# A change to a kernel

A Trainium2 kernel in Tile. Each change is traced through the code before it is run; then its result is given, and at the end why.

## The inputs

From the reference program:

~~~python
D_MODEL = 1024
BATCH = 1
SEQ = 2048
DEPTH = 1
DEC_BATCH = 1
DEC_SEQ = 32
PAST_LEN = 512
CHUNK = 64
WINDOW = 128
WIN_CHUNKS = WINDOW // CHUNK
BAND = (WIN_CHUNKS + 1) * CHUNK
HEAD_DIM = 64
ATTN_WIDTH = D_MODEL // 2
N_Q_HEADS = ATTN_WIDTH // HEAD_DIM
N_KV_HEADS = 2
GROUP = N_Q_HEADS // N_KV_HEADS
GLA_WIDTH = D_MODEL - ATTN_WIDTH
GLA_HEADS = 4
GLA_DV = GLA_WIDTH // GLA_HEADS
GLA_DK = GLA_DV // 2
GLA_LOWRANK = 16
GLA_TAU = 16.0
D_FF = 4 * D_MODEL
EPS = 1e-6
IN_SIZES = (N_Q_HEADS * HEAD_DIM,
            N_KV_HEADS * HEAD_DIM,
            N_KV_HEADS * HEAD_DIM,
            GLA_HEADS * GLA_DK,
            GLA_HEADS * GLA_DK,
            GLA_HEADS * GLA_DV,
            GLA_WIDTH,
            GLA_LOWRANK)
N_IN = sum(IN_SIZES)
IN_SPLITS = [sum(IN_SIZES[:i + 1]) for i in range(len(IN_SIZES) - 1)]
kernel_name = "hybrid_swa_sink_gla_stream_step"
_drawn_inputs = setup_inputs
def setup_inputs(seed: int = 0) -> dict:
    key = jax.random.key(seed)
    ks = jax.random.split(key, 20)
    f32 = jnp.float32
    nrm = lambda k, shape, s=1.0: jax.random.normal(k, shape, f32) * s
    return {
        "x_prompt": nrm(ks[0], (BATCH, SEQ, D_MODEL)),
        "x_sample": nrm(ks[1], (DEC_BATCH, DEC_SEQ, D_MODEL)),
        "cache_k": nrm(ks[2], (DEPTH, DEC_BATCH, WINDOW, N_KV_HEADS, HEAD_DIM)),
        "cache_v": nrm(ks[3], (DEPTH, DEC_BATCH, WINDOW, N_KV_HEADS, HEAD_DIM)),
        "state_gla": nrm(ks[4], (DEPTH, DEC_BATCH, GLA_HEADS, GLA_DK, GLA_DV)),
        "g_mix": 1.0 + nrm(ks[5], (DEPTH, D_MODEL), 0.02),
        "w_in": nrm(ks[6], (DEPTH, D_MODEL, N_IN), D_MODEL ** -0.5),
        "w_alpha": nrm(ks[7], (DEPTH, GLA_LOWRANK, GLA_HEADS * GLA_DK), GLA_LOWRANK ** -0.5),
        "b_alpha": nrm(ks[8], (DEPTH, GLA_HEADS * GLA_DK), 0.1),
        "g_q": 1.0 + nrm(ks[9], (DEPTH, HEAD_DIM), 0.02),
        "g_k": 1.0 + nrm(ks[10], (DEPTH, HEAD_DIM), 0.02),
        "sinks": nrm(ks[11], (DEPTH, N_Q_HEADS), 0.5),
        "g_gla_out": 1.0 + nrm(ks[12], (DEPTH, GLA_DV), 0.02),
        "w_out": nrm(ks[13], (DEPTH, D_MODEL, D_MODEL), D_MODEL ** -0.5),
        "g_ffn": 1.0 + nrm(ks[14], (DEPTH, D_MODEL), 0.02),
        "w_up": nrm(ks[15], (DEPTH, D_MODEL, D_FF), D_MODEL ** -0.5),
        "w_down": nrm(ks[16], (DEPTH, D_FF, D_MODEL), D_FF ** -0.5),
    }
def setup_inputs(seed=0):
    import zlib
    import numpy as np
    out = dict(_drawn_inputs(seed))
    spreads = {}
    factors = {'g_q': 199.083, 'sinks': 200.0, 'g_gla_out': 60.176, 'g_ffn': 9.937}
    for name, (base, spread) in spreads.items():
        noise = np.random.default_rng([zlib.crc32(name.encode()), seed]).standard_normal(out[name].shape)
        drawn = base * np.exp(spread * noise) if base else spread * noise
        out[name] = __import__('jax').numpy.asarray(drawn.astype(out[name].dtype))
    for name, factor in factors.items():
        out[name] = (out[name] * factor).astype(out[name].dtype)
    return out
~~~

## The kernel

This version passes the check below. Parts that the changes do not touch are left out, as marked.

~~~python
from contextlib import ExitStack
import numpy as np
import concourse.bass as bass
import concourse.tile as tile
from concourse import mybir
from concourse._compat import with_exitstack
F32 = mybir.dt.float32
F32R = mybir.dt.float32r
I32 = mybir.dt.int32
AF = mybir.ActivationFunctionType
ALU = mybir.AluOpType
AX = mybir.AxisListType
PSUM = bass.MemoryType.PSUM
DRAM = bass.MemoryType.DRAM
NOSYNC = mybir.DependencyInfo(mybir.DependencyClass.NoSync, mybir.DependencyReason.DATA)
P = 128
# ... lines 17 to 19 left out
NS = 32
EPS = 1e-6
LEVELS = (64, 32, 16, 8, 4, 2, 1)
class Builder:
    def __init__(self, ctx, tc, a, o, nt=NT, ffn=True):
# ... lines 25 to 27 left out
        self.V, self.S, self.G, self.T, self.Q = nc.vector, nc.scalar, nc.gpsimd, nc.tensor, nc.sync
# ... lines 29 to 36 left out
        tiles = list(range(nt)) + [nt]
# ... lines 38 to 48 left out
    def rows(self, t):
        return NS if t == self.nt else P
# ... lines 51 to 64 left out
        return self.psm.tile([P, 512], F32, tag="mm", name=name)
    def ps_s(self, name):
        return self.pss.tile([P, 512], F32, tag="s2", name=name)
# ... lines 68 to 72 left out
    def mm(self, out, lhsT, rhs, start, stop):
        n = 1
        for d in rhs.shape[1:]:
            n *= d
        m = 1
        for d in lhsT.shape[1:]:
            m *= d
        if rhs.dtype == F32R:
            ns = max(n / 2.4 + 2.5, 0.835 * m)
        else:
            ns = 4 * n / 2.4 + 5
            if m <= 64:
                ns /= 2
        self._pe(self.T.matmul(out, lhsT, rhs, start=start, stop=stop), ns)
    def tr(self, out, in_):
        r = in_.shape[0]
        self._pe(self.T.transpose(out=out, in_=in_, identity=self.ident[:r, :r]), 109)
    def table(self, *args, **kw):
        ins = self.S.activation(*args, **kw)
        if self.last_table is not None:
            self.tc.add_manual_dep(ins.ins, self.last_table.ins.name, NOSYNC, reason="table order")
        self.last_table = ins
    def spawn(self, gen, delay=0):
        task = [self.clock + delay, self.seq, gen]
        self.seq += 1
        self.tasks.append(task)
        return task
# ... lines 100 to 129 left out
        V = self.V
# ... lines 131 to 134 left out
        V.tensor_scalar(out=yi, in0=ms.bitcast(I32), scalar1=1, scalar2=None, op0=ALU.logical_shift_right)
        V.tensor_scalar(out=yi, in0=yi, scalar1=-1, scalar2=0x5F3759DF, op0=ALU.mult, op1=ALU.add)
        for _ in range(3):
# ... lines 138 to 141 left out
    def rms(self, xt, sq, r, name):
        ss = self.small.tile([P, 1], F32, tag="ss", name=f"ss_{name}")[:r]
        self.S.activation(sq[:r], xt[:r], AF.Square, accum_out=ss)
        self.V.tensor_scalar(out=ss, in0=ss, scalar1=1.0 / D, scalar2=EPS, op0=ALU.mult, op1=ALU.add)
        return self.rsqrt(ss, r, 1, name)
    def split_weight(self, src, hi, lo, hi_eng="act", lo_eng="pool", parts=1):
        k, c = src.shape[1], src.shape[2]
        tile_ = self.io_tile("stage")[:, : k * c].rearrange("p (k c) -> p k c", k=k)
# ... lines 150 to 159 left out
    def cols_pair(self, w, c0, name, engs=(("act", "pool"), ("act", "pool")), k0=0, nk=KB):
# ... lines 161 to 166 left out
    def wide_pairs(self, w, c0, name, engs=(("act", "pool"), ("act", "pool")), parts=range(2)):
        return [self.cols_pair(w, c0, f"{name}{j}", engs, 4 * j, 4) for j in parts]
    def rows_pair(self, w, k0, name, engs=(("act", "pool"), ("act", "pool"))):
# ... lines 170 to 174 left out
    def attention_phase(self):
        tc, a, V, S, G, Q = self.tc, self.a, self.V, self.S, self.G, self.Q
        nt = self.nt
        w_in = a["w_in"].rearrange("(k p) n -> p k n", p=P)
        with ExitStack() as ctx:
            wx = ctx.enter_context(tc.tile_pool(name="wx1a", bufs=1))
            wk = ctx.enter_context(tc.tile_pool(name="wk1a", bufs=2))
# ... lines 182 to 192 left out
            def front(t, xT=None):
# ... lines 194 to 201 left out
                h, l, off = nT[t]
# ... lines 203 to 217 left out
            def store(t):
                r = self.rows(t)
                h, l, off = nT[t]
# ... lines 221 to 253 left out
            def token_gemm(ps, t, w):
                h, l, off = nT[t]
                ts = slice(off, off + self.rows(t))
                self.gemm_wide(ps, lambda kb: h[:, kb, ts], lambda kb: l[:, kb, ts], w)
            def project_q(t):
                r = self.rows(t)
                rs = self.rstd[:r, t : t + 1]
                qk = wk.tile([P, 5, 2, 64], F32, tag="qk", name=f"qk_{t}", bufs=3)
                sq = self.io_tile(f"sq_{t}")[:, :640].rearrange("p (j v d) -> p j v d", j=5, v=2)
# ... lines 263 to 268 left out
            def project_kv(t, qk, sq):
                r = self.rows(t)
                rs = self.rstd[:r, t : t + 1]
                ps = self.ps_m(f"zkv_{t}")[:r, :272]
                token_gemm(ps, t, [[x[:, 4 * j : 4 * j + 4, :] for x in wkv] for j in range(2)])
                pk = ps[:, 0:P].rearrange("p (v d) -> p v d", v=2)
# ... lines 275 to 280 left out
                ss = self.small.tile([P, 10], F32, tag="ssqk", name=f"ssqk_{t}")[:r]
# ... lines 282 to 311 left out
            def transposed_qk(t, qk, kn, ca):
# ... lines 313 to 316 left out
                pk = self.ps_s(f"kTp_{t}")
# ... lines 318 to 323 left out
            def attend_sample(qk, kn, v, ca):
                ck = wk.tile([P, P], F32, tag="ck", name="ck", bufs=1)
                cv = wk.tile([P, P], F32, tag="cv", name="cv", bufs=1)
# ... lines 327 to 330 left out
                pt, pk = transposed_qk(nt, qk, kn, ca)
# ... lines 332 to 336 left out
                pk = self.ps_s("ckT")[:, :P]
# ... lines 338 to 344 left out
                for kvh in range(2):
                    hp = slice(kvh * 64, kvh * 64 + 64)
# ... lines 347 to 357 left out
                pa = self.ps_s("pa_s").rearrange("p (v m) -> p v m", v=4)
# ... lines 359 to 368 left out
                for kvh in range(2):
                    cs, us = slice(kvh * 64, kvh * 64 + 64), slice(kvh * P, kvh * P + P)
# ... lines 371 to 375 left out
            def attend(t, qk, kn, v, ca):
                yield 8500
                pt, pk = transposed_qk(t, qk, kn, ca)
# ... lines 379 to 384 left out
                for ch in range(2):
                    for kvh in range(2):
                        hp, cs = slice(kvh * 64, kvh * 64 + 64), slice(kvh * 64, kvh * 64 + 64)
# ... lines 388 to 398 left out
                for ch in range(2):
                    if t == 0:
                        parts.append([(vb[:, 0], 0, 64)] if ch == 0 else [(v, 0, P)])
                        k0 = P
                    elif ch == 0:
                        parts.append([(st[t - 1][1], 0, P), (vb[:, 0], P, 64)])
                        k0 = 0
                    else:
                        parts.append([(v, 64, P), (st[t - 1][2][:, 1], 0, 64)])
                        k0 = 64
                    n = sum(p[2] for p in parts[ch])
                    Pt = wk.tile([P, 4, 192], F32, tag="P", name=f"P_{t}_{ch}", bufs=4)
                    Pc.append(Pt)
                    sps = [self.ps_s(f"S_{t}_{ch}_{kvh}").rearrange("p (j k) -> p j k", j=2)[:, :, :n] for kvh in range(2)]
                    for jp in range(2):
                        for kvh in range(2):
                            hp = slice(kvh * 64, kvh * 64 + 64)
                            self.mm(
                                sps[kvh][:, jp], qT[hp, ch, 2 * jp : 2 * jp + 2, :].rearrange("p j t -> p (j t)"),
                                kW[hp, k0 : k0 + n], True, True,
                            )
                    for kvh in range(2):
                        sp = sps[kvh]
                        us = slice(2 * kvh, 2 * kvh + 2)
                        V.reduce_max(mx[:, ch, us], sp, axis=AX.X)
                        V.scalar_tensor_tensor(
                            out=negm[:, ch, us], in0=mx[:, ch, us], scalar=-0.125, in1=nsnk[:, us], op0=ALU.mult, op1=ALU.min
                        )
                        for jp in range(2):
                            u = 2 * kvh + jp
                            S.activation(
                                Pt[:, u, :n], sp[:, jp], AF.Exp, bias=negm[:, ch, u : u + 1], scale=0.125,
                                accum_out=rsum[:, ch, u : u + 1],
                            )
                    rd = softmax_tail(rsum[:, ch], negm[:, ch], snk, 4, f"{t}_{ch}")
                    Pb = wk.tile([P, 2, 2, 64], F32, tag="Pb", name=f"Pb_{t}_{ch}", bufs=4)
                    Pbs.append(Pb)
                    for _, a0, m in parts[ch]:
                        src, rb = Pt[:, :, a0 : a0 + m], rd.unsqueeze(2).broadcast_to([P, 4, m])
                        dst = src if m == P else Pb.rearrange("p jp v k -> p v jp k")
                        if m == 64:
                            src, rb = (x.rearrange("p (v jp) k -> p v jp k", v=2) for x in (src, rb))
                        (G if ch == 0 else V).tensor_tensor(out=dst, in0=src, in1=rb, op=ALU.mult)
                    yield 3000
                yield 2000
                o = self.ps_s(f"O_{t}").rearrange("p (j t) -> p j t", j=4)
                for ch in range(2):
                    ops = []
                    for vt, a0, m in parts[ch]:
                        pp = self.ps_s(f"pT_{t}_{ch}_{m}")
                        if m == P:
                            for u in range(4):
                                self.tr(pp[:, u * P : (u + 1) * P], Pc[ch][:, u, a0 : a0 + m])
                            pT = wk.tile([P, 512], F32, tag="pA", name=f"pS_{t}_{ch}_{m}")
                        else:
                            for jp in range(2):
                                self.tr(pp[:, jp * P : (jp + 1) * P], Pbs[ch][:, jp].rearrange("p v k -> p (v k)"))
                            pT = wk.tile([P, 256], F32, tag="pB", name=f"pS_{t}_{ch}_{m}")
                        S.activation(pT, pp[:, : 4 * m], AF.Copy)
                        ops.append((vt, m, pT))
                    yield 3500
                    tc_ = slice(ch * 64, ch * 64 + 64)
                    last = len(ops) - 1
                    for i, (vt, m, pT) in enumerate(ops):
                        if m == 64:
                            self.mm(o[:, :, tc_], vt, pT, i == 0, i == last)
                            continue
                        for kvh in range(2):
                            cs = slice(kvh * 64, kvh * 64 + 64)
                            self.mm(o[cs, :, tc_], vt[:, cs], pT[:, kvh * 256 : (kvh + 1) * 256], i == 0, i == last)
                aT = self.mid.tile([P, 4, P], F32, tag="mo", name=f"aT_{t}", bufs=2)
                S.activation(aT, o, AF.Copy)
                Q.dma_start(self.mixT[t][:, 0:4, :], aT)
            VB = [c.tile([P, 2, P], F32, tag=f"VB{i}", name=f"VB{i}") for i in range(4)]
            for x in VB:
                G.memset(x, 0.0)
            z = {}
            for i, t in enumerate(order):
# ... lines 477 to 491 left out
                self.spawn(attend_sample(*z.pop(t)) if t == nt else attend(t, *z.pop(t)))
# ... lines 493 to 501 left out
            self.dec0 = self.spawn(self.decay(0))
            self.gla_toks = {0: self.gla_tokens(0, self.halves[0])}
            (nh, nl), N, _ = self.gla_toks[0]
            self.head0 = [
                self.gla_cols(w, p, f"z{x}_0_{p}", lambda kb: nh[:, kb, :N], lambda kb: nl[:, kb, :N], N)
                for w, p, x in ((self.wqg, 0, "q"), (self.wqg, 1, "q"), (self.wkg, 0, "k"))
# ... lines 508 to 510 left out
    def load_gla_consts(self):
        a, c, Q, V = self.a, self.mid, self.Q, self.V
        ct = lambda shape, name, dt=F32: c.tile(shape, dt, tag=name, name=name, bufs=1)
        masks, d0 = ct([P, 7, 32], "masks", I32), ct([P, 288], "d0")
        wal, bal = ct([16, 256], "wal"), self.bal
        one, ones = ct([P, 1], "one"), ct([P, 2], "ones")
        with self.tc.issue_after(self.weights_in):
            Q.dma_start(wal, a["w_alpha"])
            Q.dma_start(d0, a["resets"])
            Q.dma_start(masks, a["masks"])
        V.memset(one, 1.0)
        V.memset(ones, 0.0)
        V.memset(ones[:64, 0:1], 1.0)
        V.memset(ones[64:, 1:2], 1.0)
        self.gla_consts = masks, d0, wal, bal, one, ones
    def prepare_gla(self, part):
        w_in = self.a["w_in"].rearrange("(k p) n -> p k n", p=P)
        if part == 0:
            self.wqg = self.cols_pair(w_in, 768, "wqg", self.GLA_ENG)
            self.wkg = self.cols_pair(w_in, 1024, "wkg", self.GLA_ENG)
            self.wvg = self.wide_pairs(w_in, 1280, "wvg", self.GLA_ENG, (0,))
        else:
            self.wvg += self.wide_pairs(w_in, 1280, "wvg", self.GLA_ENG, (1,))
    def gla_tokens(self, h, tiles):
        pair = self.tok_pair(f"nTb_{h}", 288)
        rb = self.mid.tile([P, 288], F32, tag="rb", name=f"rb_{h}")
        off = 0
        for t in tiles:
            r = self.rows(t)
            for x, src in zip(pair, self.nTd[t]):
                self.Q.dma_start(x[:, :, off : off + r].bitcast(F32), src)
            self.Q.dma_start(rb[:, off : off + r], self.rsd[t].rearrange("r o -> o r").broadcast_to([P, r]))
            off += r
        return pair, off, rb
    def gla_cols(self, wt, p, name, rh, rl, N):
        ps = self.ps_m(name)[:, :N]
        cols = slice(p * P, (p + 1) * P)
        self.gemm(ps, lambda kb: wt[0][:, kb, cols], lambda kb: wt[1][:, kb, cols], rh, rl)
        return ps
    def decay(self, h, tail=None):
        V, S, Q = self.V, self.S, self.Q
        _, d0, wal, bal, one, _ = self.gla_consts
        tiles = self.halves[h]
        N = sum(self.rows(t) for t in tiles)
        resets = d0 if h == 0 else d0[:, NS:]
        tmp = self.io_tile(f"la_{h}")
        la, ca = tmp[:, :576].rearrange("p (q t) -> p q t", q=2), tmp[:16, 576:864]
        off = 0
        for t in tiles:
            Q.dma_start(ca[:, off : off + self.rows(t)], self.cad[t])
            off += self.rows(t)
        yield 5000 + 4000 * (h == 0)
        cc = self.cc[h] = self.mid.tile([P, 2, 288], F32, tag="cc", name=f"cc_{h}")
        for p in range(2):
            ps = self.ps_s(f"la_{h}_{p}")[:, :N]
            self.mm(ps, wal[:, p * P : (p + 1) * P], ca[:, :N], True, True)
            S.activation(la[:, p, :N], ps, AF.Abs, bias=bal[:, p : p + 1])
            V.tensor_scalar(out=cc[:, p, :N], in0=ps, scalar1=bal[:, p : p + 1], scalar2=0.0, op0=ALU.add, op1=ALU.min)
        self.table(la[:, :, :N], la[:, :, :N], AF.Exp, scale=-1.0)
        self.table(la[:, :, :N], la[:, :, :N], AF.Ln, bias=one)
        if tail:
            tail(h)
        V.tensor_tensor(out=la[:, :, :N], in0=cc[:, :, :N], in1=la[:, :, :N], op=ALU.subtract)
        for p in range(2):
            V.tensor_tensor_scan(
                out=cc[:, p, :N], data0=resets, data1=la[:, p, :N], initial=0.0, op0=ALU.mult, op1=ALU.add
            )
    def gla_phase(self):
        tc, a, V, S, G, Q = self.tc, self.a, self.V, self.S, self.G, self.Q
        nt = self.nt
        with ExitStack() as ctx:
            wk = ctx.enter_context(tc.tile_pool(name="wk1b", bufs=2))
            c = ctx.enter_context(tc.tile_pool(name="c1b", bufs=1))
            masks, d0, wal, bal, one, ones = self.gla_consts
            ggla = c.tile([P, P], F32, tag="ggla", name="ggla")
# ... lines 586 to 601 stand in the diff
                    self._resume(glas[n])
            def gates(h):
                for t in halves[h]:
                    r = self.rows(t)
                    reach(len(gs) - 5, 4)
                    g = gs[t] = wk.tile([P, 512], F32, tag="g", name=f"g_{t}", bufs=5)
                    Q.dma_start(g[:r], self.rgd[t])
                    self.table(g[:r], g[:r], AF.Silu)
                    gv = g[:r].rearrange("p (h v) -> p h v", h=4)
                    G.tensor_tensor(out=gv, in0=gv, in1=ggla[:r].unsqueeze(1).broadcast_to([r, 4, P]), op=ALU.mult)
            def project(h):
# ... lines 613 to 640 stand in the diff
                    self.gemm_wide(ps, lambda kb: nh[:, kb, ts], lambda kb: nl[:, kb, ts], wvg)
                    reach(len(vs) - 3, 3)
                    vs[t] = self.io_tile(f"v_{t}")
                    S.activation(vs[t][:r, :512], ps, AF.Copy, scale=self.rstd[:r, t : t + 1])
                    vready.add(t)
                    if h == len(halves) - 1 and i == len(tiles) - 1:
                        self.prepare_ffn(2)
                    if i == 2:
# ... lines 649 to 655 stand in the diff
            def after(n, s):
                for _ in range(60):
                    if n < 0 or stage[n] >= s:
# ... lines 659 to 676 stand in the diff
                self.table(ec[:, :, :L], cv, AF.Exp, scale=1.0 / 16)
                if not first:
                    Qc = wk.tile([P, 2, P], F32, tag="Qc", name=f"Qc_{t}", bufs=3)
# ... lines 680 to 717 stand in the diff
                AT = wk.tile([P, 4, P], F32, tag="AT", name=f"AT_{t}")
                ps = self.ps_s(f"dg_{t}")
                for p in range(2):
                    for t0 in range(0, L, 64):
                        r = slice(t0, min(t0 + 64, L))
                        self.mm(ps[r, 2 * p : 2 * p + 2], qk[:, p, r], ones, True, True)
                dg = self.small.tile([P, 4], F32, tag="dg", name=f"dg_{t}")
                V.tensor_copy(dg[:L], ps[:L, :4])
                for hd in range(4):
                    S.activation(AT[:L, hd, :L], self.ident[:L, :L], AF.Copy, scale=dg[:L, hd : hd + 1])
                stage[n] = 1
                yield 4000
                def K(li):
                    return Es[0][:, li] if li < 4 else Es[1][:, li - 4]
# ... lines 732 to 770 stand in the diff
                yield from after(n - 2, 4)
                while t not in vready:
                    yield 500
# ... lines 774 to 813 stand in the diff
                pg = self.ps_s(f"gTp_{t}").rearrange("p (h t) -> p h t", h=4)[:, :, :L]
                for hd in range(4):
                    self.tr(pg[:, hd], g[:L, hd * P : (hd + 1) * P])
                gT = self.mid.tile([P, 4, P], F32, tag="mo", name=f"gT_{t}", bufs=2)
                S.activation(gT[:, :, :L], pg, AF.Copy)
                Q.dma_start(self.mixT[t][:, 4:8, :], gT[:, :, :L])
                stage[n] = 4
            gates(0)
            for h in range(len(halves)):
                if h + 1 < len(halves):
                    self.gla_toks[h + 1] = self.gla_tokens(h + 1, halves[h + 1])
                project(h)
            self.prepare_ffn(3)
            self.finish()
# ... lines 828 to 834 stand in the diff
    def load_mix(self, g, hi, lo):
        off = 0
        for t, t0, t1 in g:
            r = t1 - t0
            m = self.io_tile(f"m_{t}_{t0}")[:, : KB * r].rearrange("p (k t) -> p k t", k=KB)
            self.Q.dma_start(m, self.mixT[t][:, :, t0:t1])
            ts = slice(off, off + r)
            n = KB // len(hi)
            for j, (h, l) in enumerate(zip(hi, lo)):
                ks = slice(j * n, (j + 1) * n)
                self.S.activation(h[:, :, ts], m[:, ks], AF.Copy)
                self.V.tensor_tensor(out=l[:, :, ts], in0=m[:, ks], in1=h[:, :, ts].bitcast(F32), op=ALU.subtract)
            off += r
    def project_out(self, f, N, rhs, wo, name):
        ps = (self.ps_s if f % 2 else self.ps_m)(f"op{name}_{f}")[:, :N]
        cs = slice(f % 4 * P, (f % 4 + 1) * P)
        w = lambda kb, x: wo[f // 4][kb // 4][x][:, kb % 4, cs]
        self.gemm(ps, lambda kb: w(kb, 0), lambda kb: w(kb, 1), lambda kb: rhs(kb, 0), lambda kb: rhs(kb, 1))
        return ps
    def prepare_ffn(self, part):
        if not self.with_ffn:
            return
        if part == 0:
            self.wo = self.load_wout(0, (0,))
            return
        N = self.size(self.pieces[0][0])
        if part < 3:
            h, l = self.tok_pair(f"m{part - 1}", N)
            self.load_mix(self.pieces[0][part - 1], [h], [l])
            self.mix.append(lambda kb, x: (h, l)[x][:, kb, :])
            return
        self.wo += self.load_wout(0, (1,), (("act", "pool"), ("dve", "dve")))
        self.op0 = []
        for f in range(KB):
            ps = self.project_out(f, N, self.mix[0], self.wo, "0_0")
            if f % 3 == 0:
                tmp = self.io_tile(f"op0_{f}")
            self.op0.append(tmp[:, f % 3 * N : (f % 3 + 1) * N])
            self.S.activation(self.op0[-1], ps, AF.Copy)
    @staticmethod
    def size(g):
        return sum(t1 - t0 for _, t0, t1 in g)
    def ffn_phase(self, pieces):
        tc, a, V, S, G, Q = self.tc, self.a, self.V, self.S, self.G, self.Q
        nt = self.nt
        NM = max(self.size(g) for p in pieces for g in p)
        H = KB // 2
        with ExitStack() as ctx:
            late = ctx.enter_context(tc.tile_pool(name="late2", bufs=1))
            wk = ctx.enter_context(tc.tile_pool(name="wk2", bufs=1))
            w_up = a["w_up"].rearrange("(k p) n -> p k n", p=P)
            w_dn = a["w_down"].rearrange("(k p) n -> p k n", p=P)
            NF = a["w_up"].shape[1] // 256
            wo = self.wo
            mem = lambda pool, n, name, dt=F32R: pool.tile([P, n], dt, tag=name, name=name)
            tok = {x: [mem(late, H * NM, x + y) for y in "hl"] for x in ("T3", "B22")}
            umem = [[mem(late, NM, f"u{x}{i}") for i in range(4)] for x in "hl"]
            cmem = [mem(late, NM, f"cb{i}", F32) for i in range(2)]
            rmem = [mem(late, NM, "r0", F32), mem(late, NM + 160, "r1", F32)]
            ymem = [mem(wk, KB * NM, f"y{gi}", F32) for gi in range(2)]
            tok |= {x: [mem(wk, H * NM, x + y) for y in "hl"] for x in ("T4", "T1", "T2", "B11", "B21")}
            rmem.append(mem(wk, NM, "r2", F32))
            view = lambda x, n: x[:, : H * n].rearrange("p (k t) -> p k t", k=H)
            f32 = lambda x: x.bitcast(F32)
            def load_y(pi, gi):
                N = self.size(pieces[pi][gi])
                yt = ymem[gi][:, : KB * N].rearrange("p (k t) -> p k t", k=KB)
                off = 0
                for t, t0, t1 in pieces[pi][gi]:
                    src = (a["xT_sample"] if t == nt else a["xT_prompt"][t])[:, :, t0:t1]
                    self.y_loads = Q.dma_start(yt[:, :, off : off + t1 - t0], src).ins
                    off += t1 - t0
                return yt
            def next_mix(pi, gi):
                n = self.size(pieces[pi][gi])
                names = (("T2", "T4"), ("T3", "B22"))[gi]
                hi, lo = ([view(tok[x][y], n) for x in names] for y in range(2))
                self.load_mix(pieces[pi][gi], hi, lo)
                mix[gi] = lambda kb, x: (hi, lo)[x][kb // H][:, kb % H, :]
            def token_sums(name, N, accs):
                n = next(n for n in range(1, N) if N % n == 0 and N // n <= P)
                r = N // n
                ps = self.ps_s(f"ss_{name}")[:r, : 2 * n]
                for c in range(2 * n):
                    acc = accs[c // n][:, c % n * r : (c % n + 1) * r]
                    self.mm(ps[:, c : c + 1], acc, self.ones, True, True)
                ms = self.small.tile([P, 8], F32, tag="msy", name=f"msy_{name}", bufs=1)[:r, : 2 * n]
                V.tensor_scalar(out=ms, in0=ps, scalar1=1.0 / D, scalar2=EPS, op0=ALU.mult, op1=ALU.add)
                return self.rsqrt(ms, r, 2 * n, f"y{name}")
            def token_scale(name, N, rs, gi):
                r, n = rs.shape[0], rs.shape[1] // 2
                rb = self.ps_s(f"rb_{name}_{gi}")[:, :N]
                for c in range(n):
                    x = rs[:, gi * n + c : gi * n + c + 1].broadcast_to([r, P])
                    self.mm(rb[:, c * r : (c + 1) * r], x, self.ident[:r, :r], True, True)
                S.activation(cb[gi], rb, AF.Copy)
            def up_weights(b, name):
                raw = []
                for k in range(2):
                    x = self.io_tile("stage")[:, : H * 256].rearrange("p (k c) -> p k c", k=H)
                    self.last_load = Q.dma_start(x, w_up[:, H * k : H * k + H, 256 * b : 256 * b + 256]).ins
                    raw.append(x)
                A = lambda m, k: raw[k - 1][:, :, (m - 1) * P : m * P]
                ts = [self.w_tile(f"{name}_{i}").rearrange("p (i x k c) -> p i x k c", i=2, x=2, k=H) for i in range(4)]
                names = ("A11", "A12", "S1", "S2", "S4", "S3", "A22")
                ws = dict(zip(names, ((t[:, i, 0], t[:, i, 1]) for t in ts for i in range(2))))
                def pair(x, src):
                    h, l = ws[x]
                    S.activation(h, src, AF.Copy)
                    G.tensor_tensor(out=l, in0=src, in1=f32(h), op=ALU.subtract)
                tt = lambda o, x, y, op: G.tensor_tensor(out=o, in0=x, in1=y, op=op)
                pair("A11", A(1, 1))
                pair("A12", A(1, 2))
                pair("A22", A(2, 2))
                tt(A(2, 2), A(2, 1), A(2, 2), ALU.add)
                tt(A(2, 1), A(1, 1), A(2, 1), ALU.subtract)
                tt(A(1, 1), A(2, 2), A(1, 1), ALU.subtract)
                pair("S1", A(2, 2))
                tt(A(1, 2), A(1, 2), A(1, 1), ALU.subtract)
                pair("S2", A(1, 1))
                pair("S3", A(2, 1))
                pair("S4", A(1, 2))
                return ws
            engs = (("act", "pool"), ("act", "pool"))
            weights = lambda pi, b: (up_weights(b, f"wu{pi}_{b}"), self.rows_pair(w_dn, 2 * b, f"wd{pi}_{b}", engs))
            mix = list(self.mix)
            y = [load_y(0, gi) for gi in range(2)]
            for pi, groups in enumerate(pieces):
                N = self.size(groups[0])
                T = {x: [view(m, N) for m in tok[x]] for x in tok}
                uh, ul = ([m[:, :N] for m in u] for u in umem)
                cb, r = ([m[:, :N] for m in x] for x in (cmem, rmem))
                g = lambda f: self.gffn[:, f : f + 1]
                ws = {}
                def pair(x, k, src, scale=1.0):
                    h, l = (m[:, k, :] for m in T[x])
                    S.activation(h, src, AF.Copy, scale=scale)
                    if isinstance(scale, float):
                        V.tensor_tensor(out=l, in0=src, in1=f32(h), op=ALU.subtract)
                    else:
                        V.scalar_tensor_tensor(out=l, in0=src, scalar=scale, in1=f32(h), op0=ALU.mult, op1=ALU.subtract)
                def residual(gi, f, ps):
                    yf = y[gi][:, f, :]
                    V.tensor_tensor(out=ps, in0=ps, in1=yf, op=ALU.add)
                    S.activation(yf, ps, AF.Copy)
                    return yf
                def square(gi, f, sq):
                    acc, yf = sums[gi], y[gi][:, f, :]
                    S.activation(sq if f else acc, yf, AF.Square)
                    if f:
                        V.tensor_tensor(out=acc, in0=acc, in1=sq, op=ALU.add)
                def diff(k, out, in0, tmp):
                    S.activation(tmp, y[1][:, k, :], AF.Copy, scale=g(k))
                    V.scalar_tensor_tensor(out=out, in0=in0, scalar=g(H + k), in1=tmp, op0=ALU.mult, op1=ALU.subtract)
                def fused(x, scale, ps, op):
                    V.scalar_tensor_tensor(out=ps, in0=x, scalar=scale, in1=ps, op0=ALU.mult, op1=op)
# ... lines 991 to 994 left out
                def second_group(f, ps):
# ... lines 996 to 998 left out
                    if f < H:
                        V.tensor_tensor(out=ps, in0=ps, in1=y[0][:, f, :], op=ALU.subtract)
                        pair("T1", f, ps, g(f))
                    else:
                        k = f - H
                        diff(k, ps, ps, r[2] if f % 2 else tmp)
                        fused(y[0][:, k, :], g(k), ps, ALU.add)
                        pair("T2", k, ps)
                        fused(y[0][:, f, :], g(f), ps, ALU.subtract)
# ... lines 1008 to 1034 left out
                r0, r1, r2 = r
# ... lines 1036 to 1047 left out
                def up_first(p2):
                    p5 = product(0, "S1", "T1")
                    tt(r2, product(0, "S2", "T2"), r0)
                    rs = token_sums(pi, N, sums)
# ... lines 1052 to 1070 left out
                def down(b, gi, first=0):
# ... lines 1072 to 1074 left out
                    for f, mi in order + [(f, mi) for f in range(first, KB) for mi in range(2)]:
# ... lines 1076 to 1085 left out
                        if b == NF - 1:
                            off = 0
                            for t, t0, t1 in joined[gi]:
                                dst = self.o["yT_sample"][fs] if t == nt else self.o["yT_prompt"][fs, t0:t1]
# ... lines 1090 to 1092 left out
                for grp in groups:
                    at = [(t * P + t0, t * P + t1) for t, t0, t1 in grp if t != nt]
# ... lines 1095 to 1120 left out
    def build(self):
# ... lines 1122 to 1130 left out
        self.pieces, at = [], 0
        for n in (320, 360, 360):
            piece = []
            for gi in range(2):
# ... lines 1135 to 1137 left out
                at = end
            self.pieces.append(piece)
        self.cc, self.mix = {}, []
        with self.tc.tile_pool(name="tok1", bufs=4) as self.tok, self.tc.tile_pool(name="mid1", bufs=2) as self.mid:
# ... lines 1142 to 1148 left out
def _arrays(inputs):
    A = {k: np.asarray(v) for k, v in inputs.items()}
# ... lines 1151 to 1171 left out
    out["packed"] = np.concatenate(
        [
            np.eye(P, dtype=np.float32),
            np.tile(A["g_q"].reshape(64), 2)[:, None],
# ... lines 1176 to 1181 left out
        axis=1,
# ... lines 1183 to 1223 left out
    for name, shape in _OUTS.items():
# ... lines 1225 to 1229 left out
~~~

## The check

Each version is built for the chip and then run in the instruction-level simulator with its race detector on. The run must end, and the outputs must be finite and agree with the reference within bounds. A version can fail by a data race, a semaphore race, a deadlock, NaN or inf, wrong values, a read of memory that it has not written, or a refusal by the build. The simulator fills memory that was never written with NaN and refuses most reads of bytes that still belong to an earlier tile. Tile gives a tile its slot at its first write; tiles of one tag take their slots in the order in which the code first writes them, while other ready work may be reordered; a deadlock over slots is found when the kernel is built.

## Change 1, to the kernel above

~~~diff
--- before.py
+++ after.py
@@ -586,16 +586,13 @@
             Q.dma_start(ggla, a["g_gla"])
             St = {}
             for key in ("p", "s"):
-                St[key] = c.tile([P, 2, 2, P], F32, tag=f"S{key}", name=f"S{key}")
-                G.memset(St[key], 0.0)
-            Qb = [c.tile([P, 7, 2, 2, 64], F32, tag=f"Qb{i}", name=f"Qb{i}") for i in range(2)]
-            for x in Qb:
-                G.memset(x, 0.0)
+                St[key] = c.tile([P, 2, P], F32, tag=f"S{key}", name=f"S{key}")
+            G.memset(St["p"], 0.0)
             for p in range(2):
                 for hh in range(2):
-                    Q.dma_start(St["s"][hh * 64 : hh * 64 + 64, p, hh, :], a["state_gla"][2 * p + hh])
+                    Q.dma_start(St["s"][hh * 64 : hh * 64 + 64, p, :], a["state_gla"][2 * p + hh])
             halves = self.halves
-            vs, gs, vready, cnt, glas, stage, decs = {}, {}, set(), [0], [], {}, {0: self.dec0}
+            vs, gs, vready, glas, stage, decs = {}, {}, set(), [], {}, {0: self.dec0}
             def reach(n, s):
                 while n >= 0 and stage[n] < s:
                     self.clock = max(self.clock, glas[n][0])
@@ -613,28 +610,31 @@
                 tiles = halves[h]
                 (nh, nl), N, rb = self.gla_toks.pop(h)
                 rh, rl = (lambda kb: nh[:, kb, :N]), (lambda kb: nl[:, kb, :N])
-                qg = wk.tile([P, 2, 288], F32, tag="qg", name=f"qg_{h}")
-                kg = wk.tile([P, 2, 288], F32, tag="kg", name=f"kg_{h}")
-                for wt, dst, sc, nm in ((self.wqg, qg, 0.125, "q"), (self.wkg, kg, 1.0, "k")):
+                kq = wk.tile([P, 4 * 288], F32, tag="kq", name=f"kq_{h}")
+                offs = np.cumsum([0] + [self.rows(t) for t in tiles])
+                runs = [(0, 1, NS)] * (len(tiles) == 3) + [(N - 2 * P, 2, P)]
+                for wt, x, sc, nm in ((self.wqg, 1, 0.125, "q"), (self.wkg, 0, 1.0, "k")):
                     for p in range(2):
                         if h == 0 and self.head0:
                             ps = self.head0.pop(0)
                         else:
                             ps = self.gla_cols(wt, p, f"z{nm}_{h}_{p}", rh, rl, N)
-                        V.scalar_tensor_tensor(out=dst[:, p, :N], in0=ps, scalar=sc, in1=rb[:, :N], op0=ALU.mult, op1=ALU.mult)
+                        for at, j, L in runs:
+                            dst = kq[:, 4 * at : 4 * (at + j * L)].rearrange("q (j x p t) -> q x p j t", j=j, x=2, p=2)[:, x, p]
+                            src, rbs = (y[:, at : at + j * L].rearrange("q (j t) -> q j t", j=j) for y in (ps, rb))
+                            V.scalar_tensor_tensor(out=dst, in0=src, scalar=sc, in1=rbs, op0=ALU.mult, op1=ALU.mult)
                 wvg = self.wvg
                 if h == len(halves) - 1:
                     self.prepare_ffn(1)
                     self.prepare_ffn(0)
                 self.finish(decs[h])
-                offs = np.cumsum([0] + [self.rows(t) for t in tiles])
                 for i, t in enumerate(tiles):
                     r = self.rows(t)
                     if i < 2:
                         n = len(glas)
                         reach(n - 2, 2)
                         glas.append(None)
-                        glas[n] = self.spawn(gla_tile(n, t, int(offs[i]), qg, kg, self.cc[h]), 0 if i else 0)
+                        glas[n] = self.spawn(gla_tile(n, t, int(offs[i]), kq, self.cc[h]), 0 if i else 0)
                         self.tick()
                     ts = slice(int(offs[i]), int(offs[i]) + r)
                     ps = self.ps_m(f"zv_{t}")[:r]
@@ -649,7 +649,7 @@
                         n = len(glas)
                         reach(n - 2, 2)
                         glas.append(None)
-                        glas[n] = self.spawn(gla_tile(n, t, int(offs[i]), qg, kg, self.cc[h]), 0)
+                        glas[n] = self.spawn(gla_tile(n, t, int(offs[i]), kq, self.cc[h]), 0)
                         self.tick()
                     if i == len(tiles) - 2 and h + 1 < len(halves):
                         decs[h + 1] = self.spawn(self.decay(h + 1, gates), 1500)
@@ -659,18 +659,20 @@
                         return
                     yield 500
                 reach(n, s)
-            def gla_tile(n, t, off, qg, kg, cc):
+            def halves_of(kq, L, m):
+                a = kq[:, 0, 0]
+                return bass.AP(a.tensor, a.offset, [a.ap[0], [2 * m, L // m], [2 * L + m, 2], [1, m]])
+            def gla_tile(n, t, off, kq, cc):
                 stage[n] = 0
                 L = self.rows(t)
                 key = "s" if t == nt else "p"
                 St_ = St[key]
                 tk = slice(off, off + L)
-                q, k, cv = qg[:, :, tk], kg[:, :, tk], cc[:, :, tk]
+                kq, cv = kq[:, 4 * off : 4 * (off + L)].rearrange("q (x p t) -> q x p t", x=2, p=2), cc[:, :, tk]
+                k, q = kq[:, 0], kq[:, 1]
                 lv = [m for m in LEVELS if m < L]
                 NL = len(lv)
                 first = key == "p" and t == 0
-                Qt = Qb[cnt[0] % 2]
-                cnt[0] += 1
                 qk = wk.tile([P, 2, P], F32, tag="qkp", name=f"qkp_{t}")
                 (G if 0 else V).tensor_tensor(out=qk[:, :, :L], in0=q, in1=k, op=ALU.mult)
                 ec = wk.tile([P, 2, P], F32, tag="ec", name=f"ec_{t}", bufs=3)
@@ -680,38 +682,30 @@
                     (G if 0 else V).tensor_tensor(out=Qc[:, :, :L], in0=q, in1=ec[:, :, :L], op=ALU.mult)
                 Es = []
                 for gi, g_ in enumerate([list(range(0, 4)), list(range(4, NL + 1))]):
-                    E = wk.tile([P, 4, 2, P], F32, tag="E", name=f"E_{t}_{gi}", bufs=4)
+                    E = wk.tile([P, 4, 2 * P], F32, tag="E", name=f"E_{t}_{gi}", bufs=4)
+                    E = E[:, :, : 2 * L].rearrange("q s (p t) -> q s p t", p=2)
                     for s_, li in enumerate(g_):
-                        ev = E[:, s_, :, :L]
+                        ev = E[:, s_]
                         if li == NL:
                             G.tensor_tensor(
                                 out=ev, in0=cv[:, :, L - 1 : L].broadcast_to([P, 2, L]), in1=cv, op=ALU.subtract
                             )
                             continue
                         m = lv[li]
-                        nb = L // (2 * m)
-                        c5 = cv.rearrange("q p (n h m) -> q p n h m", h=2, m=m)
-                        e5 = ev.rearrange("q p (n h m) -> q p n h m", h=2, m=m)
-                        ref = c5[:, :, :, 0, m - 1 : m].broadcast_to([P, 2, nb, m])
-                        G.tensor_tensor(out=e5[:, :, :, 0, :], in0=ref, in1=c5[:, :, :, 0, :], op=ALU.subtract)
-                        G.tensor_tensor(out=e5[:, :, :, 1, :], in0=c5[:, :, :, 1, :], in1=ref, op=ALU.subtract)
+                        c4, e4 = (x.rearrange("q p (n u) -> q p n u", u=2 * m) for x in (cv, ev))
+                        ref = c4[:, :, :, m - 1 : m].broadcast_to([P, 2, L // (2 * m), 2 * m])
+                        G.tensor_tensor(out=e4, in0=c4, in1=ref, op=ALU.subtract)
                     ng = len(g_)
-                    self.table(E[:, :ng, :, :L], E[:, :ng, :, :L], AF.Exp, scale=1.0 / 16)
+                    S.activation(E[:, :ng], E[:, :ng], AF.Abs)
+                    self.table(E[:, :ng], E[:, :ng], AF.Exp, scale=-1.0 / 16)
                     for s_, li in enumerate(g_):
+                        ev = E[:, s_]
                         if li == NL:
+                            V.tensor_tensor(out=ev, in0=ev, in1=k, op=ALU.mult)
                             continue
                         m = lv[li]
-                        for hh in range(2):
-                            hp = slice(hh * 64, hh * 64 + 64)
-                            (G if li % 4 < 0 else V).tensor_tensor(
-                                out=Qt[hp, li, :, hh, : L // 2].rearrange("q p (n m) -> q p n m", m=m),
-                                in0=q[hp].rearrange("q p (n h m) -> q p n h m", h=2, m=m)[:, :, :, 1, :],
-                                in1=E[hp, s_, :, :L].rearrange("q p (n h m) -> q p n h m", h=2, m=m)[:, :, :, 1, :],
-                                op=ALU.mult,
-                            )
-                    V.tensor_tensor(
-                        out=E[:, :ng, :, :L], in0=E[:, :ng, :, :L], in1=k.unsqueeze(1).broadcast_to([P, ng, 2, L]), op=ALU.mult
-                    )
+                        e4 = ev.rearrange("q p (n h m) -> q (p n) h m", h=2, m=m)
+                        V.tensor_tensor(out=e4, in0=e4, in1=halves_of(kq, L, m), op=ALU.mult)
                     Es.append(E)
                 yield 9000
                 yield from after(n - 2, 3)
@@ -732,39 +726,47 @@
                 pk = self.ps_s(f"kdp_{t}")
                 kd = K(NL)
                 for p in range(2):
-                    self.tr(pk[:L, p * P : (p + 1) * P], kd[:, p, :L])
+                    self.tr(pk[:L, p * P : (p + 1) * P], kd[:, p])
                 kdT = wk.tile([P, 256], F32, tag="kdT", name=f"kdT_{t}")
                 S.activation(kdT[:L], pk[:L, :256], AF.Copy)
                 nh = max(1, L // 64)
-                for gi, (l0, l1) in enumerate(((0, 3), (3, 7)) if L == P else ((0, NL),)):
-                    ps = self.ps_s(f"A{gi}_{t}")
-                    at, c0 = {}, 0
-                    for li in range(l0, l1):
-                        w = 64 if lv[li] == 64 else L // nh // 2
-                        at[li] = ps[:, c0 : c0 + 4 * w].rearrange("s (p h x) -> s p h x", p=2, h=2)
-                        c0 += 4 * w
-                        for p in range(2):
-                            if w == 64:
-                                self.mm(at[li][p * 64 : p * 64 + 64, p], K(li)[:, p, :64], Qt[:, li, p], True, True)
-                                continue
-                            for a0 in range(nh):
-                                r = slice(a0 * 64, a0 * 64 + L // nh)
-                                self.mm(at[li][r, p], K(li)[:, p, r], Qt[:, li, p, :, a0 * w : (a0 + 1) * w], True, True)
-                    for li in range(l0, l1):
-                        m = lv[li]
-                        w = at[li].shape[3]
+                pa = [self.ps_s(f"A{hh}_{t}") for hh in range(2)]
+                at, c0 = {}, 0
+                for li, m in enumerate(lv):
+                    w = 64 if m == 64 else L // nh // 2
+                    at[li] = [x[:, c0 : c0 + 2 * w].rearrange("s (p x) -> s p x", p=2) for x in pa]
+                    c0 += 2 * w
+                    for p in range(2):
+                        for a0 in range(nh if m < 64 else 1):
+                            s0, s1 = (slice(0, 64), slice(64, P)) if m == 64 else (slice(a0 * 64, a0 * 64 + L // nh),) * 2
+                            for hh in range(2):
+                                x = K(li)[hh * 64 : hh * 64 + 64, p]
+                                q2 = x[:, s1]
+                                if m < 64:
+                                    q2 = q2.rearrange("q (n h m) -> q n h m", h=2, m=m)[:, :, 1, :]
+                                self.mm(at[li][hh][s0, p], x[:, s0], q2, True, True)
+                    if li == 2:
+                        yield 300
+                A4 = AT.rearrange("s (p h) t -> s p h t", p=2)
+                for li, m in enumerate(lv):
+                    for hh in range(2):
+                        src = at[li][hh]
                         if m == 64:
-                            for p in range(2):
-                                S.activation(AT[:64, 2 * p : 2 * p + 2, 64:], at[li][p * 64 : p * 64 + 64, p], AF.Copy)
+                            S.activation(A4[:64, :, hh, 64:], src[:64], AF.Copy)
                             continue
                         for a0 in range(nh):
                             r = slice(a0 * 64, a0 * 64 + L // nh)
-                            dst = AT[r, :, r].rearrange("s a (n h m) -> s a n h m", h=2, m=m)[:, :, :, 1, :]
-                            src = at[li][r].rearrange("s p h (n m) -> s (p h) n m", m=m)
+                            if m == 32:
+                                r1, r2 = slice(r.start, r.start + 32), slice(r.start + 32, r.stop)
+                                S.activation(A4[r1, :, hh, r2], src[r1], AF.Copy)
+                                continue
+                            w = src.shape[2]
+                            dst = A4[r, :, hh, r].rearrange("s p (n h m) -> s p n h m", h=2, m=m)[:, :, :, 1, :]
                             mk = masks[r, LEVELS.index(m), :w].rearrange("s (n m) -> s n m", m=m)
-                            V.copy_predicated(dst, mk.unsqueeze(1).broadcast_to([L // nh, 4, w // m, m]), src)
-                    if l1 < NL:
-                        yield 800
+                            V.copy_predicated(
+                                dst, mk.unsqueeze(1).broadcast_to([L // nh, 2, w // m, m]),
+                                src[r].rearrange("s p (n m) -> s p n m", m=m),
+                            )
                 stage[n] = 2
                 yield 10000 if t != nt - 1 else 5000
                 yield from after(n - 1, 3)
@@ -774,40 +776,36 @@
                 v, sq, g = vs[t][:, :512], vs[t][:, 512:], gs[t]
                 while self.clock < self.state_clock + 2500:
                     yield self.state_clock + 2500 - self.clock
-                o = self.ps_s(f"go_{t}")
+                o = [self.ps_s(f"go{hh}_{t}")[:L, :256].rearrange("t (p v) -> t p v", p=2) for hh in range(2)]
                 for p in range(2):
                     if not first:
-                        self.mm(
-                            o[:L, p * 256 : p * 256 + 256], Qc[:, p, :L], St_[:, p].rearrange("k h v -> k (h v)"), True, False
-                        )
+                        for hh in range(2):
+                            hp = slice(hh * 64, hh * 64 + 64)
+                            self.mm(o[hh][:, p], Qc[hp, p, :L], St_[hp, p], True, False)
                     for hh in range(2):
                         hd = 2 * p + hh
-                        cs = slice(hd * P, (hd + 1) * P)
-                        self.mm(o[:L, cs], AT[:L, hd, :L], v[:L, cs], first, first or hh == 1)
-                ds = self.ps_s(f"dS_{t}").rearrange("k (p h v) -> k p h v", p=2, h=2)
+                        self.mm(o[hh][:, p], AT[:L, hd, :L], v[:L, hd * P : (hd + 1) * P], first, True)
+                ds = self.ps_s(f"dS_{t}")[:, :256].rearrange("k (p v) -> k p v", p=2)
                 for p in range(2):
                     for hh in range(2):
                         k0, v0 = p * P + hh * 64, (2 * p + hh) * P
-                        self.mm(ds[hh * 64 : hh * 64 + 64, p, hh], kdT[:L, k0 : k0 + 64], v[:L, v0 : v0 + P], True, True)
+                        self.mm(ds[hh * 64 : hh * 64 + 64, p], kdT[:L, k0 : k0 + 64], v[:L, v0 : v0 + P], True, True)
                 if key == "p":
                     self.state_clock = self.clock
                 for p in range(2):
-                    for hh in range(2):
-                        hp = slice(hh * 64, hh * 64 + 64)
-                        V.scalar_tensor_tensor(
-                            out=St_[hp, p, hh, :], in0=St_[hp, p, hh, :], scalar=ec[hp, p, L - 1 : L], in1=ds[hp, p, hh, :],
-                            op0=ALU.mult, op1=ALU.add,
-                        )
-                S.activation(v[:L], o[:L], AF.Copy)
-                S.activation(sq[:L], o[:L], AF.Square)
+                    V.scalar_tensor_tensor(
+                        out=St_[:, p], in0=St_[:, p], scalar=ec[:, p, L - 1 : L], in1=ds[:, p], op0=ALU.mult, op1=ALU.add
+                    )
                 ss = self.small.tile([P, 4], F32, tag="ssg", name=f"ssg_{t}")[:L]
-                V.reduce_sum(ss, sq[:L].rearrange("p (h v) -> p h v", h=4), axis=AX.X)
+                for hd in range(4):
+                    cs = slice(hd * P, (hd + 1) * P)
+                    S.activation(sq[:L, cs], o[hd % 2][:, hd // 2], AF.Square, accum_out=ss[:, hd : hd + 1])
                 V.tensor_scalar(out=ss, in0=ss, scalar1=1.0 / P, scalar2=EPS, op0=ALU.mult, op1=ALU.add)
                 rs = self.rsqrt(ss, L, 4, f"g{t}")
                 for hd in range(4):
                     cs = slice(hd * P, (hd + 1) * P)
                     V.scalar_tensor_tensor(
-                        out=g[:L, cs], in0=v[:L, cs], scalar=rs[:, hd : hd + 1], in1=g[:L, cs], op0=ALU.mult, op1=ALU.mult
+                        out=g[:L, cs], in0=o[hd % 2][:, hd // 2], scalar=rs[:, hd : hd + 1], in1=g[:L, cs], op0=ALU.mult, op1=ALU.mult
                     )
                 stage[n] = 3
                 yield 10000 if t in (nt - 2, nt - 1) else 21000
@@ -828,7 +826,7 @@
             for key, name in (("p", "s_prompt"), ("s", "s_sample")):
                 for p in range(2):
                     for hh in range(2):
-                        Q.dma_start(self.o[name][2 * p + hh], St[key][hh * 64 : hh * 64 + 64, p, hh, :])
+                        Q.dma_start(self.o[name][2 * p + hh], St[key][hh * 64 : hh * 64 + 64, p, :])
     def load_wout(self, pi, halves=range(2), engs=(("act", "pool"), ("act", "pool"))):
         w_out = self.a["w_out"].rearrange("(k p) n -> p k n", p=P)
         return [self.wide_pairs(w_out, 512 * fh, f"wo{pi}_{fh}", engs) for fh in halves]
~~~

### Trace

1. The diff, hunk by hunk.
- Hunk 1: `St[key]` shrinks to `[P, 2, P]`; `Qb` and the memset of `St["s"]` go.
- Hunk 2: `qg`, `kg` merge into `kq` `[P, 1152]`, written through `runs`.
- Hunks 3 and 4: `kq` is passed on; `halves_of` builds an access pattern by hand; `Qt` goes.
- Hunk 5: `E` is viewed as `[P, 4, 2, L]`; one subtract per level, `Abs`, `Exp` with scale -1/16, and a product with `halves_of`.
- Hunk 6: score matmuls get K=64, into two PSUM tiles `pa` (tag `s2`), with a `yield 300` among them.
- Hunk 7: `o` becomes two PSUM tiles with a new stop flag on the `AT` matmuls; `ds` and the state update lose the `hh` axis; `ss` and `g` read `o` directly.
- Hunk 8: state stores follow the new shape.

2. Is `St["s"]` fully written without its memset? The four DMAs write `[hh*64 : hh*64+64, p, :]` for p, hh in {0,1}: all 128 partitions and both p. `St["p"]` keeps `G.memset`. No byte is unwritten.

3. Does the `kq` writer agree with the reader? The reader takes columns `4*off : 4*(off+L)` as (x, p, t). For two tiles, N=256 and `runs` = [(0,2,128)]: columns 0:1024 as (j, x, p, t), so tile j starts at 512j = 4·off. For three tiles, N=288 and `runs` = [(0,1,32), (32,2,128)]: columns 0:128, then 128:1152, with tile starts 128 = 4·32 and 640 = 4·160. This fits when the 32-row tile comes first. The lines that build `halves` are left out; `resets = d0 if h == 0 else d0[:, NS:]` points to that order. x=1 holds q and x=0 holds k, as `k, q = kq[:, 0], kq[:, 1]` reads them.

4. Does `halves_of` pick the right elements? Its base is k, p=0, t=0. The step `[2*m, L//m]` walks blocks of 2m over 2L columns, which is k for p=0 and then p=1, matching `(p n)`. For h=1 the step is 2L+m: q begins 2L after k, plus m for the second half. For L=128, m=64 the largest offset is 128+320+63 = 511, and for m=1 it is 254+257 = 511. For L=32, m=16 it is 32+80+15 = 127 = 4L-1. All steps stay inside the row, and the partitions come from `a.ap[0]`. In the new `E`, p has stride L, so `(p n)` merges at stride 2m for L=32 too.

5. Do the exponents agree? Old first half: exp((ref−c)/16); second half: exp((c−ref)/16). `la` = min(z,0) − ln(1+e^−|z|) ≤ 0, so `cc` falls along t after a reset, and both old exponents are ≤ 0. They then equal −|c−ref|/16. The spans are those of the old code, including slot NL, where c_last − c ≤ 0. The values are unchanged provided no reset falls inside a tile; the contents of `resets` are left out, but `ec[:, p, L-1]` decays the state over the whole tile. `Abs` and `Exp` cover `E[:, :ng]`, all written: 4+4 slots for L=128 and 4+2 for L=32.

6. Do the score matmuls read the right rows? `K(li)` now holds k·E in first halves and q·E in second halves. For m<64 the stationary operand `x[:, s0]` includes second-half columns, which give unwanted rows. The lines defining `masks` are left out; the old code also needed those rows dropped, since pairs with s in a second half do not belong to the level, so `copy_predicated` drops them. For m=64 and m=32 only first-half rows are copied: `src[:64]` and `src[r1]`, with r1 = 0:32 and 64:96 going to columns 32:64 and 96:128.

7. Do columns and banks fit? For L=128, c0 ends at 128 + 6·64 = 512, one bank per `pa` tile. For L=32 it ends at 5·32 = 160. hh=0 reads SBUF partitions 0:64 and writes `pa[0]`; hh=1 reads 64:128 and writes `pa[1]`. Each row tile has its own bank, so the two cannot access one bank at the same time, which the Trainium skill ("PSUM — Partial Sum Buffer") forbids to different row tiles. Every matmul has start and stop set, so clearing bits harms no open group. For m=64 only partitions 0:64 are written, and only `src[:64]` is read.

8. Do the `o` groups survive the start flags? In each `o[hh]` bank the order is: `Qc` matmul p=0 with start; `AT` matmul p=0 without start, adding on set bits; `Qc` p=1 with start, which clears bits but keeps the data of columns 0:128; `AT` p=1, adding. The p=0 group is closed before the second start. With `first`, each matmul starts and stops alone. `Qc[hp]` and `St_[hp]` begin on the same partition.

9. Can matmuls of different row shapes meet in one bank? `o[1][:, 0]` is written by the K=64 matmul on rows 64:128 and then by `AT[:L]`. For L=128 the `AT` matmul spans all rows and so overlaps the `Qc` rows. For the sample tile, L=32 and `first` is false, because `key` is "s". There `o[1]` is written by `Qc[64:128]` (row position 64) with start, and then by `AT[:32, hd, :32]` with K=32 (row position 0), on output partitions 0:32 and the same columns. Only one matmul, into `o[0]`, lies between them.

10. What orders that pair? Both are TensorE instructions, so they have queue order only, with no semaphore. The Trainium skill ("TensorE: Matmul & The Clock Gate") states that matmuls on distinct row groups run concurrently, starting a few nanoseconds apart. The PSUM page states that different row tiles may not access one bank together and that software must synchronise them. The reverse pair also occurs: `AT` hd=1 into `o[1][:, 0]` (rows 0:32), then `Qc[64:128]` into `o[1][:, 1]`, again with one matmul between. In the old code the `Qc` matmul had K=128, so its rows covered those of `AT`. No printed line puts a wait between these writes; the body of `_pe` is left out. The measured collisions are for row tiles of one tiling mode, while this pair mixes K=64 with K=32, so the conflict is likely rather than proven.

11. The remaining places. `ds` is written at column tiles 0 and 64 from rows 0:L, which is allowed, and all of `ds[:, p]` is written before the update. Each VectorE operation on `o` or `ds` has one PSUM input. `ss` columns 0 to 3 are all written by `accum_out`. ScalarE and VectorE reads of the `o` banks are serialised by Tile. Tag `s2` now holds `o[0]`, `o[1]` and `ds` together, and two `pa` tiles across the yield; the `bufs` of `pss` is left out, so no slot sum can be formed. SBUF use falls with `Qb`.

12. Weighing. Layouts, values and accumulation flags close in steps 2 to 8. The open fault is the sample tile's bank `o[1]`, written from rows 64:128 and rows 0:32 without a wait. A slot deadlock on `s2` would come earlier, at the build, but no printed line shows one. The forecast is a PSUM bank conflict, with a pass as the next most likely result.

Verdict before the run: it fails with a data race (chance of passing: 42 in 100).

### Result

The version passed the check. It also gave the right result on a Trainium2 chip.

## Why change 1 passed

A near version failed with a data race:

~~~text
PsumBankConflict: PSUM bank conflict (core 0): PE WRITE(A0_16_4689) and the earlier PE WRITE(A0_16_4689) both use PSUM bank 4, partitions 0-31, and nothing orders them: the earlier instruction is PE instruction #1910 and engine PE is only synchronized with PE instructions through #1842. PSUM collision: two Tensor Engine matmuls from different row tiles (stationary operands at SBUF partitions 0 and 64, tiling mode 64x32) write the same PSUM bank quadrant (partitions 0-31 and 0-31) without ordering. The PE array runs different row tiles of one tiling mode concurrently; on trn2 this is NRT error 1004 (PSUM_COLLISION) at 4 or more fp32 columns per matmul and silently wrong sums at 1-2 columns.
[cut]
~~~

From that version to this one (the hunks that bear on the fault; 2 others are left out):

~~~diff
--- before.py
+++ after.py
@@ -731,44 +731,41 @@
                 S.activation(kdT[:L], pk[:L, :256], AF.Copy)
                 nh = max(1, L // 64)
-                for gi, (l0, l1) in enumerate(((0, 3), (3, 7)) if L == P else ((0, NL),)):
-                    ps = self.ps_s(f"A{gi}_{t}")
-                    at, c0 = {}, 0
-                    for li in range(l0, l1):
-                        m = lv[li]
-                        w = 64 if m == 64 else L // nh // 2
-                        at[li] = ps[:, c0 : c0 + 4 * w].rearrange("s (p h x) -> s p h x", p=2, h=2)
-                        c0 += 4 * w
-                        for p in range(2):
-                            if m == 64:
-                                for hh in range(2):
-                                    hp = slice(hh * 64, hh * 64 + 64)
-                                    x = K(li)[hp, p]
-                                    self.mm(at[li][p * 64 : p * 64 + 64, p, hh], x[:, :64], x[:, 64:], True, True)
-                                continue
-                            for a0 in range(nh):
-                                r = slice(a0 * 64, a0 * 64 + L // nh)
-                                for hh in range(2):
-                                    x = K(li)[hh * 64 : hh * 64 + 64, p, r]
-                                    q2 = x.rearrange("q (n h m) -> q n h m", h=2, m=m)[:, :, 1, :]
-                                    self.mm(at[li][r, p, hh], x, q2, True, True)
-                    for li in range(l0, l1):
-                        m = lv[li]
-                        w = at[li].shape[3]
+                pa = [self.ps_s(f"A{hh}_{t}") for hh in range(2)]
+                at, c0 = {}, 0
+                for li, m in enumerate(lv):
+                    w = 64 if m == 64 else L // nh // 2
+                    at[li] = [x[:, c0 : c0 + 2 * w].rearrange("s (p x) -> s p x", p=2) for x in pa]
+                    c0 += 2 * w
+                    for p in range(2):
+                        for a0 in range(nh if m < 64 else 1):
+                            s0, s1 = (slice(0, 64), slice(64, P)) if m == 64 else (slice(a0 * 64, a0 * 64 + L // nh),) * 2
+                            for hh in range(2):
+                                x = K(li)[hh * 64 : hh * 64 + 64, p]
+                                q2 = x[:, s1]
+                                if m < 64:
+                                    q2 = q2.rearrange("q (n h m) -> q n h m", h=2, m=m)[:, :, 1, :]
+                                self.mm(at[li][hh][s0, p], x[:, s0], q2, True, True)
+                    if li == 2:
+                        yield 300
+                A4 = AT.rearrange("s (p h) t -> s p h t", p=2)
+                for li, m in enumerate(lv):
+                    for hh in range(2):
+                        src = at[li][hh]
                         if m == 64:
-                            for p in range(2):
-                                S.activation(AT[:64, 2 * p : 2 * p + 2, 64:], at[li][p * 64 : p * 64 + 64, p], AF.Copy)
-                            continue
-                        if m == 32:
-                            for r0 in (0, 64):
-                                S.activation(AT[r0 : r0 + 32, :, r0 + 32 : r0 + 64], at[li][r0 : r0 + 32].rearrange("s p h x -> s (p h) x"), AF.Copy)
+                            S.activation(A4[:64, :, hh, 64:], src[:64], AF.Copy)
                             continue
                         for a0 in range(nh):
                             r = slice(a0 * 64, a0 * 64 + L // nh)
-                            dst = AT[r, :, r].rearrange("s a (n h m) -> s a n h m", h=2, m=m)[:, :, :, 1, :]
-                            src = at[li][r].rearrange("s p h (n m) -> s (p h) n m", m=m)
+                            if m == 32:
+                                r1, r2 = slice(r.start, r.start + 32), slice(r.start + 32, r.stop)
+                                S.activation(A4[r1, :, hh, r2], src[r1], AF.Copy)
+                                continue
+                            w = src.shape[2]
+                            dst = A4[r, :, hh, r].rearrange("s p (n h m) -> s p n h m", h=2, m=m)[:, :, :, 1, :]
                             mk = masks[r, LEVELS.index(m), :w].rearrange("s (n m) -> s n m", m=m)
-                            V.copy_predicated(dst, mk.unsqueeze(1).broadcast_to([L // nh, 4, w // m, m]), src)
-                    if l1 < NL:
-                        yield 800
+                            V.copy_predicated(
+                                dst, mk.unsqueeze(1).broadcast_to([L // nh, 2, w // m, m]),
+                                src[r].rearrange("s p (n m) -> s p n m", m=m),
+                            )
                 stage[n] = 2
                 yield 10000 if t != nt - 1 else 5000
@@ -780,14 +777,13 @@
                 while self.clock < self.state_clock + 2500:
                     yield self.state_clock + 2500 - self.clock
-                o = self.ps_s(f"go_{t}")
+                o = [self.ps_s(f"go{hh}_{t}")[:L, :256].rearrange("t (p v) -> t p v", p=2) for hh in range(2)]
                 for p in range(2):
-                    for hh in range(2):
-                        hd, hp = 2 * p + hh, slice(hh * 64, hh * 64 + 64)
-                        if not first:
-                            self.mm(o[:L, hd * P : (hd + 1) * P], Qc[hp, p, :L], St_[hp, p], True, False)
+                    if not first:
+                        for hh in range(2):
+                            hp = slice(hh * 64, hh * 64 + 64)
+                            self.mm(o[hh][:, p], Qc[hp, p, :L], St_[hp, p], True, False)
                     for hh in range(2):
                         hd = 2 * p + hh
-                        cs = slice(hd * P, (hd + 1) * P)
-                        self.mm(o[:L, cs], AT[:L, hd, :L], v[:L, cs], first, first or hh == 1)
+                        self.mm(o[hh][:, p], AT[:L, hd, :L], v[:L, hd * P : (hd + 1) * P], first, True)
                 ds = self.ps_s(f"dS_{t}")[:, :256].rearrange("k (p v) -> k p v", p=2)
                 for p in range(2):
~~~

The exposed place is the score matmuls. Dropping the zero-padded `Qt` turns each K=128 matmul into two K=64 matmuls, with stationary operands at SBUF partitions 0 and 64. The rule comes from the message and agrees with the measurement in the Trainium skill ("PSUM — Partial Sum Buffer"): two row tiles of one tiling mode may not write one bank quadrant unordered, and TensorE queue order does not separate them.

The near version broke it. `ps = self.ps_s(f"A{gi}_{t}")` took both `hh` through `self.mm(at[li][r, p, hh], x, q2, True, True)`. The message names `A0_16`, bank 4 and mode 64x32, which fits the 32-row sample tile: K=64, 32 output partitions.

The protecting line is `pa = [self.ps_s(f"A{hh}_{t}") for hh in range(2)]`: rows 0:64 write only `pa[0]`, rows 64:128 only `pa[1]`. Each bank holds 128 + 6·64 = 512 columns for L=128 and 5·32 = 160 for L=32.

The split of `o` into `go{hh}` does the same for the two `Qc[hp, p, :L]` matmuls. In the near version's single `o`, they would share a bank, and the second start would clear the bits of the first open group, so `AT` would overwrite it (read from the code; the printed message reports only the score bank). With two banks each group closes before the next start.

The trace in hindsight. Step 10 went wrong: "this pair mixes K=64 with K=32, so the conflict is likely rather than proven". The pair from step 9 does stand in the passing version, with one matmul between. For L=32, `Qc[hp, p, :L]` is 64 rows by 32 columns and `AT[:L, hd, :L]` is 32 by 32: two tiling modes. The step quoted the limit of the measured rule, one tiling mode, and then assumed the hazard extends past it. The concurrency figures it leaned on were measured on tiles of equal shape. The printed shapes put the pair outside the measured case, and no same-mode pair from different rows shares a bank in the changed code, so step 12 should have forecast a pass with this pair as the residual risk.

Nothing printed here says what separates matmuls of two modes; the checker raised nothing and the chip run gave the right result. Steps 7 and 8 had the real protections, and the counts in steps 3 to 7 hold.

To carry over. When a change splits a K=128 matmul into row tiles, list for each PSUM bank the row position and the shape (K by M) of every writer. Different row positions of the same tiling mode that write one bank quadrant need separate banks, or a wait or an explicit drain between them; a pair of different modes falls outside the measured rule and is an open question, not a found fault.
